# A change to a kernel

A Trainium2 kernel in raw Bass. Each change is traced through the code before it is run; then its result is given, and at the end why.

## The inputs

From the reference program:

~~~python
D_MODEL = 1024
BATCH = 1
SEQ = 512
DEPTH = 1
DEC_BATCH = 8
DEC_SEQ = 1
PAST_LEN = 1024
PAGE_SIZE = 128
N_META = 16
N_HEADS = 8
HEAD_DIM = 64
ATTN_WIDTH = N_HEADS * HEAD_DIM
N_IDX_HEADS = 8
IDX_DIM = 64
TOPK_MAX = 256
N_BUCKETS = 32
MAX_DISTANCE = 128
POOL_WINDOWS = (2, 4, 8, 16)
POOL_GROUPS = 4
POOL_WIDTH = D_MODEL // 2
POOL_GROUP_DIM = POOL_WIDTH // POOL_GROUPS
POOL_STATE = 15
N_EXPERTS = 32
TOP_EXPERTS = 4
D_EXPERT = D_MODEL
SWIGLU_LIMIT = 7.0
SWIGLU_ALPHA = 1.702
MOE_BLOCK = 64
Q_BLOCK = 128
EPS = 1e-6
SEG_WIDTHS = (ATTN_WIDTH, ATTN_WIDTH, ATTN_WIDTH, N_IDX_HEADS * IDX_DIM, IDX_DIM, N_IDX_HEADS, POOL_WIDTH, D_MODEL, D_MODEL)
IN_WIDTH = sum(SEG_WIDTHS)
kernel_name = 'dsa_pool_moe_hybrid_step'
_drawn_inputs = setup_inputs
def setup_inputs(seed: int = 0) -> dict:
    key = jax.random.key(seed)
    ks = jax.random.split(key, 24)
    f32 = jnp.float32
    n_pages = PAST_LEN // PAGE_SIZE
    n_used = DEC_BATCH * n_pages
    n_pool = n_used + n_used // 4
    def nrm(k, shape, scale):
        return jax.random.normal(k, shape, f32) * scale
    return {
        'x_prompt': nrm(ks[0], (BATCH, SEQ, D_MODEL), 1.0),
        'x_sample': nrm(ks[1], (DEC_BATCH, DEC_SEQ, D_MODEL), 1.0),
        'cache_k': nrm(ks[2], (DEPTH, n_pool, PAGE_SIZE, N_HEADS, HEAD_DIM), 1.0),
        'cache_v': nrm(ks[3], (DEPTH, n_pool, PAGE_SIZE, N_HEADS, HEAD_DIM), 1.0),
        'cache_kidx': nrm(ks[4], (DEPTH, n_pool, PAGE_SIZE, IDX_DIM), 1.0),
        'state_pool': nrm(ks[5], (DEPTH, DEC_BATCH, POOL_STATE, POOL_WIDTH), 1.0),
        'page_table': jax.random.permutation(ks[6], n_pool)[:n_used].reshape(DEC_BATCH, n_pages).astype(jnp.int32),
        'meta_tokens': nrm(ks[7], (N_META, D_MODEL), 1.0),
        'rel_bias': nrm(ks[8], (N_BUCKETS, N_HEADS), 0.5),
        'g_mix': 1.0 + nrm(ks[9], (DEPTH, D_MODEL), 0.05),
        'w_in': nrm(ks[10], (DEPTH, D_MODEL, IN_WIDTH), D_MODEL ** -0.5),
        'w_pool_mix': nrm(ks[11], (DEPTH, POOL_GROUPS, POOL_GROUP_DIM, POOL_GROUP_DIM), POOL_GROUP_DIM ** -0.5),
        'pool_scale': 1.0 + nrm(ks[12], (DEPTH, POOL_WIDTH), 0.05),
        'w_br_attn': nrm(ks[13], (DEPTH, ATTN_WIDTH, D_MODEL), ATTN_WIDTH ** -0.5),
        'w_br_pool': nrm(ks[14], (DEPTH, POOL_WIDTH, D_MODEL), POOL_WIDTH ** -0.5),
        'w_out': nrm(ks[15], (DEPTH, D_MODEL, D_MODEL), D_MODEL ** -0.5),
        'g_ffn': 1.0 + nrm(ks[16], (DEPTH, D_MODEL), 0.05),
        'w_router': nrm(ks[17], (DEPTH, D_MODEL, N_EXPERTS), D_MODEL ** -0.5),
        'b_router': nrm(ks[18], (DEPTH, N_EXPERTS), 0.01),
        'w_gate_up': nrm(ks[19], (DEPTH, N_EXPERTS, D_MODEL, 2 * D_EXPERT), D_MODEL ** -0.5),
        'b_gate_up': nrm(ks[20], (DEPTH, N_EXPERTS, 2 * D_EXPERT), 0.01),
        'w_down': nrm(ks[21], (DEPTH, N_EXPERTS, D_EXPERT, D_MODEL), D_EXPERT ** -0.5),
        'b_down': nrm(ks[22], (DEPTH, N_EXPERTS, D_MODEL), 0.01),
        'g_final': 1.0 + nrm(ks[23], (D_MODEL,), 0.05),
    }
def setup_inputs(seed=0):
    import zlib
    import numpy as np
    out = dict(_drawn_inputs(seed))
    spreads = {}
    factors = {'b_gate_up': 8.0, 'b_down': 8.0}
    for name, (base, spread) in spreads.items():
        noise = np.random.default_rng([zlib.crc32(name.encode()), seed]).standard_normal(out[name].shape)
        drawn = base * np.exp(spread * noise) if base else spread * noise
        out[name] = jnp.asarray(drawn.astype(out[name].dtype))
    for name, factor in factors.items():
        out[name] = (out[name] * factor).astype(out[name].dtype)
    return out
~~~

## The kernel

This version passes the check below. Parts that the changes do not touch are left out, as marked.

~~~python
from contextlib import ExitStack
import concourse.bass as bass
import numpy as np
from concourse import mybir
F32 = mybir.dt.float32
BF16 = mybir.dt.bfloat16
I32 = mybir.dt.int32
U32 = mybir.dt.uint32
ALU = mybir.AluOpType
ACT = mybir.ActivationFunctionType
AX = mybir.AxisListType
POOL = mybir.EngineType.Pool
SP = mybir.EngineType.SP
P = 128
D = 1024
KD = D // P
META, SEQ, NS = 16, 512, 8
NP_ = META + SEQ
NT = NP_ + NS
HALF = NT // 2
NQ = NT - META
HQ = NQ // 2
NTILE = 5
# ... lines 24 to 34 left out
NE, TOPE = 32, 4
CAP = 96
SLOTS = 128
GRP = 32
PASSES = -(-NQ // CAP)
SELS = NE + 1
ROUNDS = 3
SEG = 512
# ... lines 43 to 48 left out
RING = 4096
KEYS = [META + P * (t + 1) for t in range(QT)]
TROWS = [P, P, P, P, NS]
# ... lines 52 to 55 left out
def build_step(nc, xT, xnat, consts, g_mix, w_mt, w_v, w_mix, pool_scale, w_bra, w_brp, w_out,
# ... lines 57 to 60 left out
    with ctx:
        def sb(name, shape, dt=F32):
            return ctx.enter_context(nc.sbuf_tensor(name, shape, dt))
# ... lines 64 to 67 left out
        y_acc = dram("y_acc", (NQ + CAP, D))
        h_rows = dram("h_rows", (NQ + CAP, D))
        wi_row = dram("wi_row", (NS, H))
        W6 = sb("weight_ring", [P, 6 * RING])
        X1 = sb("region_x1", [P, KD * NT])
        X2 = sb("region_x2", [P, KD * NT])
        KI = sb("region_ki", [P, NT])
        WR = sb("region_w", [P, 4 * 1024])
# ... lines 76 to 83 left out
        mq = sb("mq", [2, 32])[:, :]
        mq4 = sb("mq4", [2, P])[:, :]
        dnew = sb("dnew", [32, 2, 32])[:, :, :]
        bias_new = sb("bias_new", [P, 1])[:, :]
        idx_i = [sb(f"idx_i{n}", [P, 1], I32) for n in range(2)]
        cnt_i = sb("cnt_i", [1, 8], I32)
        pt_sb = sb("pt_sb", [1, NS * NPAGE], I32)
        choices = sb("choices", [P, NTILE * SELS * 3])
        with ExitStack() as early:
            HR, QK, QI, VN = [early.enter_context(nc.sbuf_tensor(name, [P, n], F32)) for name, n in
# ... lines 94 to 99 stand in the diff
            n = int(np.prod(shape))
            v = region[:, at:at + n]
            names = "abcd"[:len(shape)]
            if len(shape) == 1:
                return v
            return v.rearrange(f"p ({' '.join(names)}) -> p {' '.join(names)}", **dict(zip(names[1:], shape[1:])))
        def slot(n):
            return n * RING
        ident = cst[:, C_ID:C_ID + P]
        tri = cst[:, C_TRI:C_TRI + P]
        iota96 = cst[:, C_IOTA:C_IOTA + CAP]
        iota_e = cst[:, C_EXP:C_EXP + NE]
# ... lines 112 to 169 left out
        gfin = part(WR, D, D)
# ... lines 171 to 174 left out
        rt_g = part(WR, 3648, NTILE, NE)
        rt_e = part(WR, 3808, NTILE, 8)
        rt_w = part(WR, 3848, NTILE, TOPE)
        rt_br = part(WR, 3872, NE)
        rt_cnt = part(WR, 3904, NE)
# ... lines 180 to 187 stand in the diff
        b_rows = part(XR, 2176 + 8 * SEG, ROUNDS * SEG)
        b_wide = part(XR, 2176 + 11 * SEG, ROUNDS, SEG)
        hTe = part(XR, 1280, KD, CAP)
        iota_b = part(XR, 2048, SLOTS)
        gate_t = [part(XR, 2176 + 4 * SEG * n, SEG) for n in range(2)]
# ... lines 193 to 200 stand in the diff
        psc_sb = small(8, 4)
        wi_nat = small(12, 40).rearrange("p (t h) -> p t h", h=H)
        wcol = small(52)
# ... lines 204 to 209 left out
        rms2 = small(194, 5)
        eps_t = small(200)
        sum4 = small(201, 5)
        gcol = [small(206 + n) for n in range(2)]
        spare = small(208)
        unused = [small(209 + n) for n in range(2)]
        top_v = part(WR, 3936, NTILE, 8)
        top_i = part(WR, 3976, NTILE, 8).bitcast(U32)
        PS = ctx.enter_context(nc.psum_tensor("PS", [P, 8, 512], F32))
        PSF = PS[:, :, :].rearrange("p a b -> p (a b)")
        def bank(n, w=512, at=0):
            return PSF[:, 512 * n + at:512 * n + at + w]
        PB = [PS[:, 0:2, :], PS[:, 2:4, :]]
        GB = [PS[:, 2 * n:2 * n + 2, :] for n in range(4)]
        AB = [PSF[:, 4 * 512:6 * 512], PSF[:, 6 * 512:8 * 512]]
        SB_ = [PSF[:, 0:1024], PSF[:, 6 * 512:8 * 512]]
        PTB = [bank(2), bank(3)]
        RX = bank(1)
        SS = PS[:, 4:6, :]
        PTR = [PSF[32 * n:32 * n + META, 5 * 512:5 * 512 + P] for n in range(2)]
        L_g = [bank(4, 256), bank(5, 256)]
        L_n = [bank(6, 1)[0:32], bank(7, 1)[0:32]]
        O_g = [bank(5), bank(6)]
        AO = [bank(4), bank(5)]
# ... lines 234 to 247 stand in the diff
        kv_full = [sem(f"kv_full{n}") for n in range(2)]
        r_full = [sem(f"ring_full{n}") for n in range(6)]
        gath = [sem(f"gathered{n}") for n in range(2)]
        x_full = [sem(f"x_full{n}") for n in range(4)]
        yf_full = [sem(f"yf_full{n}") for n in range(NTILE)]
        scat = [sem(f"scattered{n}") for n in range(2)]
# ... lines 254 to 275 left out
        def _(sp):
# ... lines 277 to 360 left out
            for t in range(NTILE):
                sp.dma_start(xn(t)[0:TROWS[t]], xnat[t * P:t * P + TROWS[t]]).then_inc(S["xn_in"], 16)
# ... lines 363 to 366 left out
            sp.dma_start(gfin, g_final.partition_broadcast(P)).then_inc(S["late_in"], 16)
            sp.dma_start(rt_br, b_router.partition_broadcast(P)).then_inc(S["late_in"], 16)
            for n, t in enumerate(WO_ORDER):
                sp.wait_ge(S["dve_taken"], KD + n + 1)
                sp.dma_start(y_acc[t * P:t * P + TROWS[t]], xn(t)[0:TROWS[t]]).then_inc(S["acc_init"], 16)
                sp.wait_ge(S["hf_done"], n + 1)
                sp.dma_start(h_rows[t * P:t * P + TROWS[t]], hf(t)[0:TROWS[t]]).then_inc(S["acc_init"], 16)
            for c in range(2):
# ... lines 375 to 381 stand in the diff
                with sp.Fori(first, NE) as e:
                    sp.wait_ge(S["round_done"], (b * NE + e - 1) * ROUNDS + 1)
                    ring_load(0, e)
                    sp.wait_ge(S["round_done"], (b * NE + e - 1) * ROUNDS + 2)
                    ring_load(2, e)
                    sp.wait_ge(S["round_done"], (b * NE + e - 1) * ROUNDS + 3)
                    ring_load(1, e)
                    ring_load(3, e)
                    sp.wait_ge(S["b_wide_done"], b * NE + e)
                    bias_load(e)
                    for c in range(2):
                        sp.wait_ge(S["down_done"], (b * NE + e - 1) * 2 + c + 1)
                        ring_load(4 + c, e)
# ... lines 395 to 409 stand in the diff
            n = [0]
            po.memset(ones[:, :], 1.0).then_inc(S["ones_set"], 1)
            po.memset(eps_t, EPS).then_inc(S["eps_set"], 1)
# ... lines 413 to 489 left out
            for i, (t, h) in enumerate(HEADS):
# ... lines 491 to 495 left out
                back = 512 - META - P * t
# ... lines 497 to 500 left out
            link(po, po.memset(zrow[0:CAP], 0.0), "po_step", n)
            for a in range(2):
                po.dma_start(y_acc[NQ:NQ + CAP, 512 * a:512 * a + 512], zrow[0:CAP]).then_inc(scat[a], 16)
                po.wait_ge(scat[a], 16)
                po.dma_start(h_rows[NQ:NQ + CAP, 512 * a:512 * a + 512], zrow[0:CAP]).then_inc(S["zero_rows"], 16)
            po.wait_ge(S["zero_rows"], 32)
            po.wait_ge(S["acc_init"], 16 * 2 * NTILE)
            def gather(b, e, u):
                po.wait_ge(S["idx_ready"], b * SELS + e + 1)
                po.sem_inc(S["pool_may"], 1)
# ... lines 511 to 537 stand in the diff
        def _(act):
            def take(j, dst, src, func=ACT.Copy, scale=1.0):
                act.wait_ge(S["proj_done"], j + 1)
                return nc.scalar.activation(dst, src, func, scale=scale)
# ... lines 542 to 547 left out
            for k in range(KD):
                if k % 2 == 0:
                    act.wait_ge(x_full[k // 2], 16)
                act.activation(sq[:, k, :], x_in[:, k, :], ACT.Square).then_inc(S["sq_done"], 1)
# ... lines 552 to 612 left out
            def pt_out(i):
# ... lines 614 to 619 left out
                rest, out = (PTR[i % 2], pt_r[i % 4]) if t == 3 else (PTB[i % 2][:, full:full + P], pt[i % 4][:, full:full + P])
# ... lines 621 to 625 left out
            for i, (t, h) in enumerate(HEADS):
                w = KEYS[t]
                act.wait_ge(S["lgp_done"], i + 1)
                act.activation(lg[i % 4][:, 0:w], lg[i % 4][:, 0:w], ACT.Exp, bias=nmax[:, i:i + 1], scale=-1.0,
                               accum_out=esum[:, i:i + 1]).then_inc(S["exp_done"], 1)
# ... lines 631 to 644 left out
            for n, t in enumerate(WO_ORDER):
# ... lines 646 to 650 left out
                act.activation(hf(t)[0:r], xn(t)[0:r], ACT.Square, accum_out=rms[0:r, t:t + 1]).then_inc(S["row_ms"], 1)
                act.wait_ge(S["row_ms"], 2 * n + 1)
                act.activation(rms[0:r, t:t + 1], rms[0:r, t:t + 1], ACT.Sqrt, bias=eps_t[0:r], scale=1.0 / D).then_inc(S["row_ms"], 1)
# ... lines 654 to 657 left out
            act.activation(rt_w, rt_w, ACT.Exp).then_inc(S["sel_ready"], 1)
            def hTe_out(n):
# ... lines 660 to 698 stand in the diff
        def _(pe):
            used = [0]
# ... lines 701 to 1010 left out
            def pick(n, e, u):
                pe.wait_ge(S["cmp_ready"], n)
                for t in range(NTILE):
                    mm = pe.matmul(bank(6, 6, 400 + 8 * u), cmpm[u][:, t, :], gx[:, t, bass.ds(e, 1), :].rearrange("p a x -> p (a x)"),
                                   start=(t == 0), stop=(t == NTILE - 1))
                mm.then_inc(S["slot_ready"], 1)
            def pick_rows_first():
                pe.wait_ge(S["cmp_ready"], 1)
# ... lines 1019 to 1024 stand in the diff
                for t in range(NTILE):
                    mm = pe.matmul(bank(RANK, 3, 200), cmpm[0][:, t, :], gx[:, t, 0, 3:6], start=(t == 0), stop=(t == NTILE - 1))
                mm.then_inc(S["gate_picked"], 1)
            def turn_rows(n, half, u):
                pe.wait_ge(gath[u], half * 16)
                for k in range(KD):
                    mm = pe.transpose(bank(5 + k // 4, CAP, CAP * (k % 4)), xg[u][0:CAP, P * k:P * k + P], ident[0:CAP, 0:CAP])
                mm.then_inc(S["xt_ready"], 1)
            def weights(c):
                return W6[:, slot(c):slot(c + 1)].rearrange("p (k x) -> p k x", k=KD)
            w_dn = W6[:, slot(4):slot(6)].rearrange("p (k x) -> p k x", k=KD)
            def gu_round(out, units, ks=range(KD)):
                for k in ks:
                    for j, (c, g) in enumerate(units):
                        mm = pe.matmul(out[GRP * j:GRP * j + GRP], hTe[:, k, GRP * g:GRP * g + GRP], weights(c)[:, k, :], start=(k == 0), stop=(k == KD - 1))
                if k == KD - 1:
                    mm.then_inc(S["round_done"], 1)
            def down_wide(ks):
                for k in ks:
                    for j, (q, g) in enumerate(((0, 0), (0, 1), (0, 2), (1, 2))):
                        pe.matmul(bank(3)[GRP * j:GRP * j + GRP], actT[:, k, GRP * g:GRP * g + GRP], w_dn[:, k, 512 * q:512 * q + 512],
                                  start=(k == 0), stop=(k == KD - 1))
            def down_rest(ks):
                for k in ks:
                    for j, (q, g) in enumerate(((2, 0), (2, 1), (3, 0), (3, 1))):
# ... lines 1050 to 1119 stand in the diff
            n = [0]
            L = lambda ins: link(dve, ins, "dve_step", n)
            dve.wait_ge(S["gmix_in"], 16)
            for k in range(KD):
                if k % 2 == 0:
                    dve.wait_ge(x_full[k // 2], 16)
                dve.tensor_scalar(xw[:, k, :], x_in[:, k, :], gmix_sb[:, k:k + 1], None, ALU.mult).then_inc(S["xg_done"], 1)
                if k % 2:
                    dve.wait_ge(S["sq_done"], k + 1)
                    if k == 1:
                        dve.tensor_tensor(ss, sq[:, 0, :], sq[:, 1, :], ALU.add).then_inc(S["sq_sum"], 1)
# ... lines 1131 to 1253 left out
            def find(n):
# ... lines 1255 to 1265 left out
                if t == 4:
                    L(ins)
                    ins = dve.tensor_tensor(rt_m[:, 4, :], rt_m[:, 4, :], valid.broadcast_to([P, NE]), ALU.mult)
# ... lines 1269 to 1310 left out
            def gates():
# ... lines 1312 to 1319 left out
                dve.tensor_reduce(rt_g, rt_eg.rearrange("p t k e -> p t e k"), AX.X, ALU.add).then_inc(S["g_ready"], 1)
                dve.wait_ge(S["g_ready"], 1)
                L(dve.tensor_copy(gx[:, :, 0:NE, 3], rt_g))
                L(dve.tensor_tensor(rt_eg[:, :, 1, :], rt_g, gx[:, :, 0:NE, 3], ALU.subtract))
                L(dve.tensor_copy(gx[:, :, 0:NE, 4], rt_eg[:, :, 1, :]))
                dve.tensor_tensor(gx[:, :, 0:NE, 5], rt_eg[:, :, 1, :], gx[:, :, 0:NE, 4], ALU.subtract).then_inc(S["gx_ready"], 1)
                dve.wait_ge(S["acc_init"], 16 * 2 * NTILE)
                dve.memset(b_rows, 0.0).then_inc(S["zero_late"], 1)
                dve.memset(act_t[1][64:P], 0.0).then_inc(S["zero_late"], 1)
                dve.wait_ge(S["gate_picked"], 1)
# ... lines 1330 to 1335 stand in the diff
            def slot_rows(nsel, u, gate=False):
                dve.wait_ge(S["slot_ready"], nsel)
                sl = bank(6, 6, 400 + 8 * u)
                dve.scalar_tensor_tensor(out=unused[u][0:CAP], in0=trash[0:CAP], scalar=sl[0:CAP, 2:3], in1=trash[0:CAP], op0=ALU.mult, op1=ALU.subtract)\
                    .then_inc(S["unused_done"], 1)
                if gate:
                    dve.tensor_reduce(gcol[u], sl[:, 3:6], AX.X, ALU.add).then_inc(S["gcol_set"], 1)
                dve.wait_ge(S["unused_done"], 2 * nsel - 1)
                dve.scalar_tensor_tensor(out=unused[u][0:CAP], in0=sl[0:CAP, 1:2], scalar=-float(P), in1=unused[u][0:CAP], op0=ALU.mult, op1=ALU.add)\
                    .then_inc(S["unused_done"], 1)
                dve.wait_ge(S["unused_done"], 2 * nsel)
# ... lines 1347 to 1424 stand in the diff
            fin_row(NTILE - 1)
def constants():
# ... lines 1427 to 1430 left out
    c[:, C_IOTA:C_IOTA + CAP] = np.arange(CAP)
# ... lines 1432 to 1516 left out
~~~

## The check

Each version is built for the chip and then run in the instruction-level simulator with its race detector on. The run must end, and the outputs must be finite and agree with the reference within bounds. A version can fail by a data race, a semaphore race, a deadlock, NaN or inf, wrong values, a read of memory that it has not written, or a refusal by the build. The simulator fills memory that was never written with NaN and refuses most reads of bytes that still belong to an earlier tile.

## Change 1, to the kernel above

~~~diff
--- before.py
+++ after.py
@@ -94,6 +94,10 @@
                               (("region_h", KD * NT), ("region_qk", 8 * NT), ("region_qi", 4 * NT), ("region_v", NTILE * AW))]
         XR = sb("region_experts", [P, 2176 + 14 * SEG])
         actT = sb("act_turned", [P, KD, CAP])
+        iota_row = sb("iota_row", [P, P])[:, :]
+        idx_f = sb("idx_f", [P, 1])[:, :]
+        warm = sb("warm", [P, 1])[:, :]
+        idx_t = sb("idx_t", [P, NTILE])[:, :]
         def rows_of(t):
             return slice(META + P * t, META + P * t + TROWS[t])
         def part(region, at, *shape):
@@ -180,8 +184,8 @@
         rt_before = part(X1, 3 * D, NTILE + 1, NE)
         posv = part(X1, 4 * D, NTILE, SELS)
         gx = choices[:, :].bitcast(BF16).rearrange("p (t e x) -> p t e x", t=NTILE, e=SELS)
-        gT = part(X2, 700, NTILE, P)
-        bd_sb = part(X2, 1340, D)
+        back = part(X2, 700, NTILE, P)
+        y_last = part(X2, 1340, D)
         xg = [part(X1, D * n, D) for n in range(2)]
         ysc = [part(X1, D * (2 + n), D) for n in range(2)]
         cmpm = [part(XR, NTILE * SLOTS // 2 * n, NTILE * SLOTS // 2).bitcast(BF16).rearrange("p (t s) -> p t s", t=NTILE) for n in range(2)]
@@ -193,8 +197,8 @@
         up_t = [part(XR, 2176 + 4 * SEG * n + SEG, SEG) for n in range(2)]
         sg_t = [part(XR, 2176 + 4 * SEG * n + 2 * SEG, SEG) for n in range(2)]
         act_t = [part(XR, 2176 + 4 * SEG * n + 3 * SEG, SEG) for n in range(2)]
-        yf = part(W6, 0, NTILE, D)
-        junk = part(W6, slot(2), D)
+        yf = [part(W6, D * t, D) if t < 4 else part(W6, slot(2), D) for t in range(NTILE)]
+        junk = part(W6, slot(2) + D, D)
         def small(at, n=1):
             return smalls[:, at:at + n]
         gmix_sb = small(0, 8)
@@ -234,14 +238,14 @@
         names = """Lqk_done acc_done acc_init actT_ready act_full act_taken all_added ao_scaled ao_taken
         as_ready attn_s_done b_mult b_rows_in b_wide_done bd_in bias_in biased causal_done clamp_done
         cmp_ready cnt_ready cst_in dots_ready down_done dve_step dve_taken eps_set exp_done exps_done fin_gb
-        fin_rs fin_sq fin_y gT_done gT_turned g_ready gate_picked gated gb_ready gcol_set gmix_in gx_ready
+        fin_rs fin_sq fin_y back_ready gT_done gT_turned g_ready gate_picked gated gb_ready gcol_set gmix_in gx_ready
         hTe_ready h_done hfT_ready hfT_taken hf_done idx_ready kidx_in kinew_set kvu late_in lgp_done lgs_done
         log_taken m_done m_ready mask_done mb_done mb_ready mq_done mxT_ready nmax_s og_ready om_done ones_set
         out_done po_step pool_done pool_may pool_pad proj_done psT_ready ps_norm pt_ready pt_taken ptz_done
         pv_pair rank_ready relu_done rms_set round_done router_ready row_ms rsumT_ready rsum_set s_ready
         sel_ready sidx_taken sig_done slot5_set slot_ready slots_moved small_in smask_done sq_done sq_sum
         ss_ready stT_in strip_in sums_ready turned unused_done up_full vnew_in vtail_out warm_set wblk_done
-        wcol_in wiT_in wi_out wo0_in wo1_in wv_in xg_done xn_in xt_ready y_ready zero_late zero_rows zi_set
+        wcol_in wiT_in wi_out wo0_in wo1_in wv_in xg_done xn_in xt_ready y_ready y_rest zero_late zero_rows zi_set
         zq_done zq_zero ztmp_in""".split()
         S = {n: sem(n) for n in names}
         w_full = [sem(f"w_full{n}") for n in range(4)]
@@ -375,7 +379,7 @@
                 ring_load(c, 0)
             sp.wait_ge(S["acc_init"], 16 * 2 * NTILE)
             sp.wait_ge(S["hfT_ready"], NTILE)
-            sp.dma_start(bd_sb[0:NE], b_down).then_inc(S["bd_in"], 16)
+            sp.dma_start(y_last[CAP:P], b_down).then_inc(S["bd_in"], 16)
             sp.wait_ge(S["zero_late"], 1)
             bias_load(0)
             def experts(b, first):
@@ -395,15 +399,17 @@
             experts(0, 1)
             sp.wait_ge(S["cnt_ready"], 1)
             most = sp.value_load(cnt_i[0:1, 0:1], min_val=0, max_val=NQ)
-            with sp.Fori(1, PASSES) as b:
-                with sp.If(b * CAP < most):
-                    experts(b, 0)
+            with sp.If(CAP < most):
+                with sp.Fori(1, PASSES) as b:
+                    with sp.If(b * CAP < most):
+                        experts(b, 0)
             sp.wait_ge(S["all_added"], 1)
+            sp.wait_ge(S["round_done"], (NE - 1) * ROUNDS + 2)
             for t in range(NTILE):
-                sp.dma_start(yf[0:TROWS[t], t, :], y_acc[t * P:t * P + TROWS[t]]).then_inc(yf_full[t], 16)
+                sp.dma_start(yf[t][0:TROWS[t]], y_acc[t * P:t * P + TROWS[t]]).then_inc(yf_full[t], 16)
             for t in range(NTILE):
                 sp.wait_ge(S["fin_y"], t + 1)
-                sp.dma_start(o_y[t * P:t * P + TROWS[t]], yf[0:TROWS[t], t, :]).then_inc(S["out_done"], 16)
+                sp.dma_start(o_y[t * P:t * P + TROWS[t]], yf[t][0:TROWS[t]]).then_inc(S["out_done"], 16)
             sp.wait_ge(S["out_done"], 16 * (4 + NTILE))
         @block.gpsimd
         def _(po):
@@ -511,27 +517,36 @@
                 po.indirect_dma_start(xg[u][0:CAP], None, h_rows, bass.IndirectOffsetOnAxis(ap=idx_i[u][0:CAP, :], axis=0),
                                       bounds_check=NQ - 1, oob_is_err=False)\
                     .then_inc(gath[u], 16)
-            def experts(b):
+            def pair(b, i, first=False, last=False):
+                for u in range(2):
+                    e = i * 2 + u
+                    gather(b, e + 1, 1 - u)
+                    if u == 0:
+                        po.wait_ge(scat[1], (b * (NE // 2) + i + (1 if first else 0)) * 16)
+                    else:
+                        po.wait_ge(scat[0], (b * (NE // 2) + i + 2) * 16)
+                    if last and u == 1:
+                        continue
+                    po.wait_ge(S["y_ready"], b * NE + e + 2)
+                    po.sem_inc(S["pool_may"], 1)
+                    po.indirect_dma_start(y_acc, bass.IndirectOffsetOnAxis(ap=idx_i[u][0:CAP, :], axis=0),
+                                          ysc[u][0:CAP], None, compute_op=ALU.add).then_inc(scat[u], 16)
+            def experts(b, first=False):
                 gather(b, 0, 0)
-                with po.Fori(0, NE // 2) as i:
-                    for u in range(2):
-                        e = i * 2 + u
-                        gather(b, e + 1, 1 - u)
-                        if u == 0:
-                            po.wait_ge(scat[1], (b * (NE // 2) + i + 1) * 16)
-                        else:
-                            po.wait_ge(scat[0], (b * (NE // 2) + i + 2) * 16)
-                        po.wait_ge(S["y_ready"], b * NE + e + 2)
-                        po.sem_inc(S["pool_may"], 1)
-                        po.indirect_dma_start(y_acc, bass.IndirectOffsetOnAxis(ap=idx_i[u][0:CAP, :], axis=0),
-                                              ysc[u][0:CAP], None, compute_op=ALU.add).then_inc(scat[u], 16)
-                po.wait_ge(scat[1], (b * (NE // 2) + NE // 2 + 1) * 16)
-            experts(0)
+                with po.Fori(0, NE // 2 - 1 if first else NE // 2) as i:
+                    pair(b, i, first)
+                if not first:
+                    po.wait_ge(scat[1], (b * (NE // 2) + NE // 2) * 16)
+            def last_pair():
+                pair(0, NE // 2 - 1, True, True)
+            experts(0, True)
             po.wait_ge(S["cnt_ready"], 1)
             most = po.value_load(cnt_i[0:1, 0:1], min_val=0, max_val=NQ)
-            with po.Fori(1, PASSES) as b:
-                with po.If(b * CAP < most):
-                    experts(b)
+            last_pair()
+            with po.If(CAP < most):
+                with po.Fori(1, PASSES) as b:
+                    with po.If(b * CAP < most):
+                        experts(b)
             po.wait_ge(S["cnt_ready"], 1)
             po.memset(spare, 0.0).then_inc(S["all_added"], 1)
         @block.scalar
@@ -660,39 +675,52 @@
                 act.wait_ge(S["xt_ready"], n)
                 act.activation(hTe.rearrange("p (a k) s -> p a (k s)", a=2), PS[:, 5:7, 0:4 * CAP], ACT.Copy).then_inc(S["hTe_ready"], 1)
             tA = bank(7).rearrange("p (k s) -> p k s", k=4)
-            def experts(b):
+            def pair(b, i, first=False, last=False):
+                for u in range(2):
+                    e = i * 2 + u
+                    ne = b * NE + e
+                    act.wait_ge(S["clamp_done"], ne * 2 + 1)
+                    act.activation(sg_t[0], gate_t[0], ACT.Sigmoid, scale=1.702).then_inc(S["sig_done"], 1)
+                    act.wait_ge(S["turned"], ne * 2 + 1)
+                    act.activation(actT[:, 0:4, :], tA[:, :, 0:CAP], ACT.Copy)
+                    act.activation(actT[:, 4:8, 64:CAP], tA[:, :, CAP:SLOTS], ACT.Copy).then_inc(S["actT_ready"], 1)
+                    act.wait_ge(S["clamp_done"], ne * 2 + 2)
+                    act.activation(sg_t[1][0:64], gate_t[1][0:64], ACT.Sigmoid, scale=1.702).then_inc(S["sig_done"], 1)
+                    if last and u == 1:
+                        act.activation(warm, eps_t, ACT.Sqrt)
+                    act.wait_ge(S["turned"], ne * 2 + 2)
+                    act.activation(actT[:, 4:8, 0:64], tA[:, :, 0:64], ACT.Copy).then_inc(S["actT_ready"], 1)
+                    hTe_out(b * SELS + e + 2)
+                    if last and u == 1:
+                        act.wait_ge(S["down_done"], ne * 2 + 2)
+                        act.activation(y_last[0:CAP, 0:512], bank(3)[0:CAP], ACT.Copy)
+                        act.activation(y_last[0:64, 768:D], bank(4, 256)[64:SLOTS], ACT.Copy).then_inc(S["y_ready"], 1)
+                        continue
+                    act.wait_ge(scat[u], (b * (NE // 2) + i + (1 if u == 0 or first else 0)) * 16)
+                    act.wait_ge(S["down_done"], ne * 2 + 2)
+                    act.activation(ysc[u][0:CAP, 0:512], bank(3)[0:CAP], ACT.Copy)
+                    act.activation(ysc[u][64:CAP, 512:D], bank(3)[CAP:SLOTS], ACT.Copy)
+                    act.activation(ysc[u][0:64, 512:768], bank(4, 256)[0:64], ACT.Copy)
+                    act.activation(ysc[u][0:64, 768:D], bank(4, 256)[64:SLOTS], ACT.Copy).then_inc(S["y_ready"], 1)
+            def experts(b, first=False):
                 hTe_out(b * SELS + 1)
-                with act.Fori(0, NE // 2) as i:
-                    for u in range(2):
-                        e = i * 2 + u
-                        ne = b * NE + e
-                        act.wait_ge(S["clamp_done"], ne * 2 + 1)
-                        act.activation(sg_t[0], gate_t[0], ACT.Sigmoid, scale=1.702).then_inc(S["sig_done"], 1)
-                        act.wait_ge(S["turned"], ne * 2 + 1)
-                        act.activation(actT[:, 0:4, :], tA[:, :, 0:CAP], ACT.Copy)
-                        act.activation(actT[:, 4:8, 64:CAP], tA[:, :, CAP:SLOTS], ACT.Copy).then_inc(S["actT_ready"], 1)
-                        act.wait_ge(S["clamp_done"], ne * 2 + 2)
-                        act.activation(sg_t[1][0:64], gate_t[1][0:64], ACT.Sigmoid, scale=1.702).then_inc(S["sig_done"], 1)
-                        act.wait_ge(S["turned"], ne * 2 + 2)
-                        act.activation(actT[:, 4:8, 0:64], tA[:, :, 0:64], ACT.Copy).then_inc(S["actT_ready"], 1)
-                        hTe_out(b * SELS + e + 2)
-                        act.wait_ge(scat[u], (b * (NE // 2) + i + 1) * 16)
-                        act.wait_ge(S["down_done"], ne * 2 + 2)
-                        act.activation(ysc[u][0:CAP, 0:512], bank(3)[0:CAP], ACT.Copy)
-                        act.activation(ysc[u][64:CAP, 512:D], bank(3)[CAP:SLOTS], ACT.Copy)
-                        act.activation(ysc[u][0:64, 512:768], bank(4, 256)[0:64], ACT.Copy)
-                        act.activation(ysc[u][0:64, 768:D], bank(4, 256)[64:SLOTS], ACT.Copy).then_inc(S["y_ready"], 1)
+                with act.Fori(0, NE // 2 - 1 if first else NE // 2) as i:
+                    pair(b, i, first)
+            def last_pair():
+                pair(0, NE // 2 - 1, True, True)
             act.sem_inc(S["y_ready"], 1)
-            experts(0)
+            experts(0, True)
             act.wait_ge(S["cnt_ready"], 1)
             most = act.value_load(cnt_i[0:1, 0:1], min_val=0, max_val=NQ)
-            with act.Fori(1, PASSES) as b:
-                with act.If(b * CAP < most):
-                    experts(b)
+            last_pair()
+            with act.If(CAP < most):
+                with act.Fori(1, PASSES) as b:
+                    with act.If(b * CAP < most):
+                        experts(b)
             for t in range(NTILE):
                 r = TROWS[t]
                 act.wait_ge(S["fin_gb"], t + 1)
-                act.activation(junk[0:r], yf[0:r, t, :], ACT.Square, accum_out=rms2[0:r, t:t + 1]).then_inc(S["fin_sq"], 1)
+                act.activation(junk[0:r], yf[t][0:r], ACT.Square, accum_out=rms2[0:r, t:t + 1]).then_inc(S["fin_sq"], 1)
                 act.wait_ge(S["fin_sq"], t + 1)
                 act.activation(rms2[0:r, t:t + 1], rms2[0:r, t:t + 1], ACT.Sqrt, bias=eps_t[0:r], scale=1.0 / D).then_inc(S["fin_rs"], 1)
         @block.tensor
@@ -1019,6 +1047,11 @@
                 for t in range(NTILE):
                     mm = pe.matmul(bank(6, 3, 400), cmpm[0][:, t, :], gx[:, t, 0, 0:3], start=(t == 0), stop=(t == NTILE - 1))
                 mm.then_inc(S["slot_ready"], 1)
+            def turn_gates():
+                pe.wait_ge(S["g_ready"], 1)
+                for t in range(4):
+                    pe.matmul(bank(2, P, P * t)[CAP:P], rt_g[:, t, :], ident, start=True, stop=True)
+                pe.matmul(bank(7, P)[CAP:P], rt_g[:, 4, :], ident, start=True, stop=True).then_inc(S["gT_turned"], 1)
             def pick_gates_first():
                 pe.wait_ge(S["gx_ready"], 1)
                 pe.matmul(bank(RANK, NE, NE * NTILE), ones[:, :], rt_before[:, NTILE, :], start=True, stop=True)
@@ -1050,70 +1083,76 @@
                         mm = pe.matmul(bank(4, 256)[GRP * j:GRP * j + GRP], actT[:, k, GRP * g:GRP * g + GRP], w_dn[:, k, 256 * q:256 * q + 256],
                                        start=(k == 0), stop=(k == KD - 1))
                 mm.then_inc(S["down_done"], 1)
+            def pair(b, i, first=False, last=False):
+                for u in range(2):
+                    e = i * 2 + u
+                    ne = b * NE + e
+                    pe.wait_ge(r_full[0], (ne + 1) * 16)
+                    pe.wait_ge(r_full[1], (ne + 1) * 16)
+                    pe.wait_ge(S["hTe_ready"], b * SELS + e + 1)
+                    gu_round(bank(0), ((0, 0), (0, 1), (0, 2), (1, 2)))
+                    pick(b * SELS + e + 2, e + 1, 1 - u)
+                    pe.wait_ge(r_full[2], (ne + 1) * 16)
+                    pe.wait_ge(r_full[3], (ne + 1) * 16)
+                    gu_round(bank(1), ((2, 0), (2, 1), (2, 2), (3, 2)))
+                    rest = ((1, 0), (1, 1), (3, 0), (3, 1))
+                    gu_round(bank(2), rest, range(6))
+                    pe.wait_ge(S["act_full"], ne * 2 + 1)
+                    for k in range(4):
+                        mm = pe.transpose(bank(7, P, P * k), act_t[0][:, P * k:P * k + P], ident)
+                    mm.then_inc(S["turned"], 1)
+                    gu_round(bank(2), rest, range(6, KD))
+                    pe.wait_ge(S["actT_ready"], ne * 2 + 1)
+                    pe.wait_ge(S["y_ready"], ne + 1)
+                    pe.wait_ge(r_full[4], (ne + 1) * 16)
+                    down_wide(range(4))
+                    down_rest(range(4))
+                    pe.wait_ge(S["act_full"], ne * 2 + 2)
+                    for k in range(4):
+                        mm = pe.transpose(bank(7, P, P * k), act_t[1][:, P * k:P * k + P], ident)
+                    mm.then_inc(S["turned"], 1)
+                    if u == 0:
+                        turn_rows(b * SELS + e + 2, b * (NE // 2) + i + 1, 1)
+                    else:
+                        turn_rows(b * SELS + e + 2, b * (NE // 2 + 1) + i + 2, 0)
+                    pe.wait_ge(S["actT_ready"], ne * 2 + 2)
+                    pe.wait_ge(r_full[5], (ne + 1) * 16)
+                    down_wide(range(4, KD))
+                    down_rest(range(4, KD))
             def experts(b, first=False):
                 if first:
                     pick_rows_first()
+                    turn_gates()
                 else:
                     pick(b * SELS + 1, 0, 0)
                 turn_rows(b * SELS + 1, b * (NE // 2 + 1) + 1, 0)
                 if first:
                     pick_gates_first()
                     pe.wait_ge(S["zero_late"], 2)
-                with pe.Fori(0, NE // 2) as i:
-                    for u in range(2):
-                        e = i * 2 + u
-                        ne = b * NE + e
-                        pe.wait_ge(r_full[0], (ne + 1) * 16)
-                        pe.wait_ge(r_full[1], (ne + 1) * 16)
-                        pe.wait_ge(S["hTe_ready"], b * SELS + e + 1)
-                        gu_round(bank(0), ((0, 0), (0, 1), (0, 2), (1, 2)))
-                        pick(b * SELS + e + 2, e + 1, 1 - u)
-                        pe.wait_ge(r_full[2], (ne + 1) * 16)
-                        pe.wait_ge(r_full[3], (ne + 1) * 16)
-                        gu_round(bank(1), ((2, 0), (2, 1), (2, 2), (3, 2)))
-                        rest = ((1, 0), (1, 1), (3, 0), (3, 1))
-                        gu_round(bank(2), rest, range(6))
-                        pe.wait_ge(S["act_full"], ne * 2 + 1)
-                        for k in range(4):
-                            mm = pe.transpose(bank(7, P, P * k), act_t[0][:, P * k:P * k + P], ident)
-                        mm.then_inc(S["turned"], 1)
-                        gu_round(bank(2), rest, range(6, KD))
-                        pe.wait_ge(S["actT_ready"], ne * 2 + 1)
-                        pe.wait_ge(S["y_ready"], ne + 1)
-                        pe.wait_ge(r_full[4], (ne + 1) * 16)
-                        down_wide(range(4))
-                        down_rest(range(4))
-                        pe.wait_ge(S["act_full"], ne * 2 + 2)
-                        for k in range(4):
-                            mm = pe.transpose(bank(7, P, P * k), act_t[1][:, P * k:P * k + P], ident)
-                        mm.then_inc(S["turned"], 1)
-                        if u == 0:
-                            turn_rows(b * SELS + e + 2, b * (NE // 2) + i + 1, 1)
-                        else:
-                            turn_rows(b * SELS + e + 2, b * (NE // 2 + 1) + i + 2, 0)
-                        pe.wait_ge(S["actT_ready"], ne * 2 + 2)
-                        pe.wait_ge(r_full[5], (ne + 1) * 16)
-                        down_wide(range(4, KD))
-                        down_rest(range(4, KD))
+                with pe.Fori(0, NE // 2 - 1 if first else NE // 2) as i:
+                    pair(b, i, first)
+            def last_pair():
+                pair(0, NE // 2 - 1, True, True)
             experts(0, True)
             pe.wait_ge(S["cnt_ready"], 1)
             most = pe.value_load(cnt_i[0:1, 0:1], min_val=0, max_val=NQ)
-            with pe.Fori(1, PASSES) as b:
-                with pe.If(b * CAP < most):
-                    experts(b)
-            pe.wait_ge(S["g_ready"], 1)
-            for t in range(4):
-                pe.transpose(bank(2, P, P * t)[0:NE], rt_g[:, t, :], ident)
-            pe.transpose(bank(7, P)[0:NE], rt_g[:, 4, :], ident).then_inc(S["gT_turned"], 1)
+            last_pair()
+            with pe.If(CAP < most):
+                pe.wait_ge(S["y_rest"], 1)
+                with pe.Fori(1, PASSES) as b:
+                    with pe.If(b * CAP < most):
+                        experts(b)
+                pe.wait_ge(S["all_added"], 1)
             pe.wait_ge(S["bd_in"], 16)
             pe.wait_ge(S["gT_done"], 1)
+            pe.wait_ge(S["back_ready"], 1)
+            pe.wait_ge(S["y_ready"], NE + 1)
+            pe.wait_ge(S["y_rest"], 1)
             for t in range(NTILE):
-                if t == 1:
-                    pe.wait_ge(S["all_added"], 1)
                 if t == 4:
                     pe.wait_ge(S["fin_gb"], 1)
                 for a in range(2):
-                    mm = pe.matmul(GB[t % 4][0:TROWS[t], a, :], gT[0:NE, t, 0:TROWS[t]], bd_sb[0:NE, 512 * a:512 * a + 512], start=True, stop=True)
+                    mm = pe.matmul(GB[t % 4][0:TROWS[t], a, :], back[:, t, 0:TROWS[t]], y_last[:, 512 * a:512 * a + 512], start=True, stop=True)
                 mm.then_inc(S["gb_ready"], 1)
         @block.vector
         def _(dve):
@@ -1330,6 +1369,17 @@
                 dve.tensor_reduce(gcol[0], bank(RANK, 3, 200), AX.X, ALU.add).then_inc(S["gcol_set"], 1)
                 L(dve.tensor_reduce(rt_cnt[0:1, 0:1], bank(RANK, NE, NE * NTILE)[0:1], AX.X, ALU.max))
                 dve.tensor_copy(cnt_i[0:1, 0:1], rt_cnt[0:1, 0:1]).then_inc(S["cnt_ready"], 1)
+                dve.wait_ge(S["gT_turned"], 1)
+                dve.tensor_copy(back[CAP:P, 0:4, :], bank(2)[CAP:P].rearrange("p (t x) -> p t x", t=4))
+                dve.tensor_copy(back[CAP:P, 4, :], bank(7, P)[CAP:P]).then_inc(S["gT_done"], 1)
+                dve.tensor_copy(iota_row[:, 0:CAP], iota96)
+                L(dve.tensor_scalar(iota_row[:, CAP:P], iota96[:, 0:P - CAP], float(CAP), None, ALU.add))
+            def last_rows(u):
+                L(dve.tensor_tensor(idx_f[0:CAP], bank(6, 1, 400 + 8 * u)[0:CAP], unused[u][0:CAP], ALU.subtract))
+                L(dve.scalar_tensor_tensor(out=idx_t[0:CAP], in0=iota_e[0:CAP, 0:NTILE], scalar=-float(P),
+                                           in1=idx_f[0:CAP].broadcast_to([CAP, NTILE]), op0=ALU.mult, op1=ALU.add))
+                dve.tensor_tensor(back[0:CAP], iota_row[0:CAP].unsqueeze(1).broadcast_to([CAP, NTILE, P]),
+                                  idx_t[0:CAP].unsqueeze(2).broadcast_to([CAP, NTILE, P]), ALU.is_equal).then_inc(S["back_ready"], 1)
             def compare(e, u):
                 dve.tensor_tensor(cmpm[u], iota_b.unsqueeze(1).broadcast_to([P, NTILE, SLOTS]),
                                   posv[:, :, bass.ds(e, 1)].broadcast_to([P, NTILE, SLOTS]), ALU.is_equal).then_inc(S["cmp_ready"], 1)
@@ -1347,78 +1397,86 @@
                 dve.tensor_tensor(idx_i[u][0:CAP, :], sl[0:CAP, 0:1], unused[u][0:CAP], ALU.subtract).then_inc(S["idx_ready"], 1)
             def index(nsel, u):
                 slot_rows(nsel, u, gate=True)
+            def pair(b, i, first=False, last=False):
+                for u in range(2):
+                    e = i * 2 + u
+                    ne = b * NE + e
+                    dve.wait_ge(S["b_rows_in"], (ne + 1) * 16)
+                    compare(e + 1, 1 - u)
+                    dve.stream_shuffle(b_wide.rearrange("p r x -> p (r x)"), b_rows, [0] * GRP).then_inc(S["b_wide_done"], 1)
+                    dve.wait_ge(S["b_wide_done"], ne + 1)
+                    dve.wait_ge(S["round_done"], ne * ROUNDS + 1)
+                    dve.tensor_tensor(gate_t[0], bank(0), b_wide[:, 0, :], ALU.add).then_inc(S["biased"], 1)
+                    dve.wait_ge(S["biased"], ne * 4 + 1)
+                    dve.tensor_scalar(gate_t[0], gate_t[0], 7.0, None, ALU.min).then_inc(S["clamp_done"], 1)
+                    if u == 0:
+                        dve.wait_ge(scat[1], (b * (NE // 2) + i + (1 if first else 0)) * 16)
+                    else:
+                        dve.wait_ge(scat[0], (b * (NE // 2) + i + 2) * 16)
+                    index(b * SELS + e + 2, 1 - u)
+                    dve.wait_ge(S["gcol_set"], b * SELS + e + 1)
+                    dve.wait_ge(S["sig_done"], ne * 2 + 1)
+                    dve.scalar_tensor_tensor(out=gate_t[0], in0=gate_t[0], scalar=gcol[u], in1=sg_t[0], op0=ALU.mult, op1=ALU.mult)\
+                        .then_inc(S["gated"], 1)
+                    dve.wait_ge(S["round_done"], ne * ROUNDS + 2)
+                    dve.tensor_tensor(up_t[0], bank(1), b_wide[:, 1, :], ALU.add).then_inc(S["biased"], 1)
+                    dve.wait_ge(S["biased"], ne * 4 + 2)
+                    dve.tensor_scalar(up_t[0], up_t[0], 7.0, -7.0, ALU.min, ALU.max).then_inc(S["up_full"], 1)
+                    dve.wait_ge(S["gated"], ne * 2 + 1)
+                    dve.wait_ge(S["up_full"], ne * 2 + 1)
+                    dve.scalar_tensor_tensor(out=act_t[0], in0=up_t[0], scalar=1.0, in1=gate_t[0], op0=ALU.add, op1=ALU.mult)\
+                        .then_inc(S["act_full"], 1)
+                    dve.wait_ge(S["round_done"], ne * ROUNDS + 3)
+                    dve.tensor_tensor(gate_t[1][0:64], bank(2)[0:64], b_wide[0:64, 2, :], ALU.add).then_inc(S["biased"], 1)
+                    dve.wait_ge(S["biased"], ne * 4 + 3)
+                    dve.tensor_scalar(gate_t[1][0:64], gate_t[1][0:64], 7.0, None, ALU.min).then_inc(S["clamp_done"], 1)
+                    dve.tensor_tensor(up_t[1][0:64], bank(2)[64:P], b_wide[64:P, 2, :], ALU.add).then_inc(S["biased"], 1)
+                    dve.wait_ge(S["biased"], ne * 4 + 4)
+                    dve.tensor_scalar(up_t[1][0:64], up_t[1][0:64], 7.0, -7.0, ALU.min, ALU.max).then_inc(S["up_full"], 1)
+                    dve.wait_ge(S["sig_done"], ne * 2 + 2)
+                    dve.scalar_tensor_tensor(out=gate_t[1][0:64], in0=gate_t[1][0:64], scalar=gcol[u][0:64], in1=sg_t[1][0:64],
+                                             op0=ALU.mult, op1=ALU.mult).then_inc(S["gated"], 1)
+                    dve.wait_ge(S["gated"], ne * 2 + 2)
+                    dve.wait_ge(S["up_full"], ne * 2 + 2)
+                    dve.scalar_tensor_tensor(out=act_t[1][0:64], in0=up_t[1][0:64], scalar=1.0, in1=gate_t[1][0:64],
+                                             op0=ALU.add, op1=ALU.mult).then_inc(S["act_full"], 1)
+                    if last and u == 0:
+                        last_rows(1)
+                    if last and u == 1:
+                        dve.wait_ge(S["down_done"], ne * 2 + 2)
+                        dve.tensor_copy(y_last[64:CAP, 512:D], bank(3)[CAP:SLOTS])
+                        dve.tensor_copy(y_last[0:64, 512:768], bank(4, 256)[0:64]).then_inc(S["y_rest"], 1)
             def experts(b, first=False):
                 compare(0, 0)
                 if first:
                     gates()
                 else:
                     index(b * SELS + 1, 0)
-                with dve.Fori(0, NE // 2) as i:
-                    for u in range(2):
-                        e = i * 2 + u
-                        ne = b * NE + e
-                        dve.wait_ge(S["b_rows_in"], (ne + 1) * 16)
-                        compare(e + 1, 1 - u)
-                        dve.stream_shuffle(b_wide.rearrange("p r x -> p (r x)"), b_rows, [0] * GRP).then_inc(S["b_wide_done"], 1)
-                        dve.wait_ge(S["b_wide_done"], ne + 1)
-                        dve.wait_ge(S["round_done"], ne * ROUNDS + 1)
-                        dve.tensor_tensor(gate_t[0], bank(0), b_wide[:, 0, :], ALU.add).then_inc(S["biased"], 1)
-                        dve.wait_ge(S["biased"], ne * 4 + 1)
-                        dve.tensor_scalar(gate_t[0], gate_t[0], 7.0, None, ALU.min).then_inc(S["clamp_done"], 1)
-                        if u == 0:
-                            dve.wait_ge(scat[1], (b * (NE // 2) + i + 1) * 16)
-                        else:
-                            dve.wait_ge(scat[0], (b * (NE // 2) + i + 2) * 16)
-                        index(b * SELS + e + 2, 1 - u)
-                        dve.wait_ge(S["gcol_set"], b * SELS + e + 1)
-                        dve.wait_ge(S["sig_done"], ne * 2 + 1)
-                        dve.scalar_tensor_tensor(out=gate_t[0], in0=gate_t[0], scalar=gcol[u], in1=sg_t[0], op0=ALU.mult, op1=ALU.mult)\
-                            .then_inc(S["gated"], 1)
-                        dve.wait_ge(S["round_done"], ne * ROUNDS + 2)
-                        dve.tensor_tensor(up_t[0], bank(1), b_wide[:, 1, :], ALU.add).then_inc(S["biased"], 1)
-                        dve.wait_ge(S["biased"], ne * 4 + 2)
-                        dve.tensor_scalar(up_t[0], up_t[0], 7.0, -7.0, ALU.min, ALU.max).then_inc(S["up_full"], 1)
-                        dve.wait_ge(S["gated"], ne * 2 + 1)
-                        dve.wait_ge(S["up_full"], ne * 2 + 1)
-                        dve.scalar_tensor_tensor(out=act_t[0], in0=up_t[0], scalar=1.0, in1=gate_t[0], op0=ALU.add, op1=ALU.mult)\
-                            .then_inc(S["act_full"], 1)
-                        dve.wait_ge(S["round_done"], ne * ROUNDS + 3)
-                        dve.tensor_tensor(gate_t[1][0:64], bank(2)[0:64], b_wide[0:64, 2, :], ALU.add).then_inc(S["biased"], 1)
-                        dve.wait_ge(S["biased"], ne * 4 + 3)
-                        dve.tensor_scalar(gate_t[1][0:64], gate_t[1][0:64], 7.0, None, ALU.min).then_inc(S["clamp_done"], 1)
-                        dve.tensor_tensor(up_t[1][0:64], bank(2)[64:P], b_wide[64:P, 2, :], ALU.add).then_inc(S["biased"], 1)
-                        dve.wait_ge(S["biased"], ne * 4 + 4)
-                        dve.tensor_scalar(up_t[1][0:64], up_t[1][0:64], 7.0, -7.0, ALU.min, ALU.max).then_inc(S["up_full"], 1)
-                        dve.wait_ge(S["sig_done"], ne * 2 + 2)
-                        dve.scalar_tensor_tensor(out=gate_t[1][0:64], in0=gate_t[1][0:64], scalar=gcol[u][0:64], in1=sg_t[1][0:64],
-                                                 op0=ALU.mult, op1=ALU.mult).then_inc(S["gated"], 1)
-                        dve.wait_ge(S["gated"], ne * 2 + 2)
-                        dve.wait_ge(S["up_full"], ne * 2 + 2)
-                        dve.scalar_tensor_tensor(out=act_t[1][0:64], in0=up_t[1][0:64], scalar=1.0, in1=gate_t[1][0:64],
-                                                 op0=ALU.add, op1=ALU.mult).then_inc(S["act_full"], 1)
+                with dve.Fori(0, NE // 2 - 1 if first else NE // 2) as i:
+                    pair(b, i, first)
+            def last_pair():
+                pair(0, NE // 2 - 1, True, True)
             experts(0, True)
             dve.wait_ge(S["cnt_ready"], 1)
             most = dve.value_load(cnt_i[0:1, 0:1], min_val=0, max_val=NQ)
-            with dve.Fori(1, PASSES) as b:
-                with dve.If(b * CAP < most):
-                    dve.tensor_scalar(iota_b, iota_b, float(CAP), None, ALU.add).then_inc(S["slots_moved"], 1)
-                    dve.wait_ge(S["slots_moved"], b)
-                    experts(b)
+            last_pair()
+            with dve.If(CAP < most):
+                with dve.Fori(1, PASSES) as b:
+                    with dve.If(b * CAP < most):
+                        dve.tensor_scalar(iota_b, iota_b, float(CAP), None, ALU.add).then_inc(S["slots_moved"], 1)
+                        dve.wait_ge(S["slots_moved"], b)
+                        experts(b)
             def fin_row(t):
                 r = TROWS[t]
                 dve.wait_ge(S["fin_rs"], t + 1)
                 L(dve.reciprocal(rms2[0:r, t:t + 1], rms2[0:r, t:t + 1]))
-                dve.scalar_tensor_tensor(out=yf[0:r, t, :], in0=yf[0:r, t, :], scalar=rms2[0:r, t:t + 1], in1=gfin[0:r],
+                dve.scalar_tensor_tensor(out=yf[t][0:r], in0=yf[t][0:r], scalar=rms2[0:r, t:t + 1], in1=gfin[0:r],
                                          op0=ALU.mult, op1=ALU.mult).then_inc(S["fin_y"], 1)
-            dve.wait_ge(S["gT_turned"], 1)
-            dve.wait_ge(S["bd_in"], 16)
-            L(dve.tensor_copy(gT[0:NE, 0:4, :], bank(2)[0:NE].rearrange("p (t x) -> p t x", t=4)))
-            dve.tensor_copy(gT[0:NE, 4, :], bank(7, P)[0:NE]).then_inc(S["gT_done"], 1)
             for t in range(NTILE):
                 r = TROWS[t]
                 dve.wait_ge(yf_full[t], 16)
                 dve.wait_ge(S["gb_ready"], t + 1)
-                y2 = yf[0:r, t, :].rearrange("p (a b) -> p a b", a=2)
+                y2 = yf[t][0:r].rearrange("p (a b) -> p a b", a=2)
                 dve.tensor_tensor(y2, GB[t % 4][0:r], y2, ALU.add).then_inc(S["fin_gb"], 1)
                 if t:
                     fin_row(t - 1)
~~~

### Trace

1. Hunks in order.
- New SBUF `iota_row`, `idx_f`, `warm`, `idx_t`: 512+4+4+20 bytes per partition.
- `gT`, `bd_sb` become `back` (X2 700..1340) and `y_last` (1340..2364), on all 128 partitions.
- `yf` becomes a list: tiles 0-3 at W6 0..4096, tile 4 at slot 2, `junk` 1024 columns later.
- Semaphores `back_ready`, `y_rest` added.
- SP: `b_down` goes to `y_last[CAP:P]`; outer If; extra `round_done` wait.
- Pool, ACT, PE, DVE: 15 looped pairs plus `last_pair`; expert 31 is not scattered.
- PE: `turn_gates` into banks 2 and 7, partitions 96-127; the final matmul uses `back` and `y_last`.
- DVE: gate copies, `iota_row`, `last_rows`, part of `y_last`.

2. Space and operands. Growth is 540 bytes per partition, less than 1 KiB; no total can be formed. Starts at 96 with 32 partitions and at 64 with 32 or 64 partitions are quadrant starts. `turn_gates` output is 32 x 128 at column tile 96, the form `gu_round` already uses with j=3. All are legal.

3. Can scatter counts stall? Each `scat` starts at 16. Pass 0: scat[0] gains 16x16, ending at 272; scat[1] gains 15x16, ending at 256. Pool pair 0 waits scat[1] at (0+1)*16 = 16. A middle pair, i=7, waits 128. Pair 15 waits 256, then scat[0] at (15+2)*16 = 272, which expert 30's scatter supplies. Pass 1, i=0: DVE and Pool wait (16+0)*16 = 256 on scat[1]; ACT u=1 waits 256. The end of pass 1 waits (16+16)*16 = 512 = 256+256. The formulas with `1 if first else 0` agree.

4. `y_ready`: 1 from `sem_inc`, 31 from experts 0-30, 1 from `y_last`, 33 in all. PE before expert 31's down waits 32; the end waits `NE + 1` = 33. In overflow, pass 1's first down also waits 33, and PE has taken `y_rest` first. No cycle appears.

5. Is `all_added` sound with the final Pool wait skipped for `first`? `last_pair` waits scat[1] 256 at u=0 and scat[0] 272 at u=1, so all 31 scatters have landed before `po.memset(spare, 0.0)`.

6. Does loading `yf` overwrite live weights? Slot 0 serves round 1 only and slot 2 round 2 only; `rest` uses chunks 1 and 3. SP waits `round_done` at 31*3+2 = 95, the end of expert 31's second round. Slots 0 and 2 are free then, and down reads slots 4 and 5.

7. `turn_gates`: rt_g is complete at `g_ready`. Could a NaN in tile 4's idle rows spread, now that this is a true matmul? `pick` already contracts `gx`, copied from rt_g, over all 128 rows, so it had to be finite. Bank 2 is overwritten by expert 0's third round. Before it PE runs `pick(2, 1, 1)`, waiting `cmp_ready` 2; that compare follows the DVE copies out of banks 2 and 7. Bank 7's next write also waits `act_full`. Earlier readers of banks 2 and 7 are in left-out lines.

8. Values. `last_rows(1)` in trip u=0, e=30, follows `index(32, 1)`, which is the selection of expert 31. idx_f = sl0 - unused, the same expression as `idx_i`; idx_t = idx_f - 128t; comparison with 0..127 gives the one-hot row. The fill of `trash` is left out; if it points at row 520 or above, unused slots hit columns 8 and up of tile 4, and the matmul takes only `0:TROWS[t]` = 8. `iota_e` is taken as 0..31; its fill is left out. The four `y_last` blocks tile [0:96] x 1024, and the DMA fills 96-127. `back` gets 0-95 from the compare and 96-127 from the gate copies. PE waits `bd_in`, `gT_done`, `back_ready`, `y_ready`, `y_rest`.

9. ACT and DVE drain expert 31 together. ACT reads bank 3 [0:96], DVE bank 3 [96:128]; ACT bank 4 [64:128], DVE bank 4 [0:64]. The quadrants differ, and the Trainium skill's PSUM page says different quadrants of one bank may be accessed at once. No collision.

10. Final GB writes without a general `all_added`: banks 0-2 are covered by `act_full`, 3-4 by `y_ready` 33 and `y_rest`. Bank 5 and bank 6's ACT read are covered by `hTe_out(33)` preceding `y_ready` on ACT; DVE's reads of bank 6 precede `y_rest`; bank 7 is covered by `actT_ready`. Overflow adds `all_added`. That closes the end.

11. Bank 6 around `last_rows`. Its first instruction reads `bank(6, 1, 400 + 8 * u)[0:CAP]`, column 408, partitions 0-95, after DVE's `act_full` 62. Which PE writes to bank 6 can be concurrent? PE after `act_full` 62 issues four transposes into bank 7, then `turn_rows(32, 16, 1)`, whose k=4..7 write `bank(5 + k // 4, ...)` = bank 6, columns 0..383, all partitions.

12. What gates that `turn_rows`? Only `pe.wait_ge(gath[u], half * 16)` = 256. The gather waits `idx_ready` 32, incremented by the last instruction of `index(32, 1)`, which stands far before `last_rows`. `act_full` is likewise incremented before it. `back_ready` is awaited only at PE's end. So nothing orders the DVE read with PE's write to the same bank and quadrants; ACT's `hTe_out(32)` read of bank 6 is unordered with it too.

13. Did the old code keep this order? In `slot_rows` every read of `sl` precedes the `idx_ready` increment, so gather and `turn_rows` come after. The new read falls outside that chain. `pick(33, 32, 0)` waits `cmp_ready` 33 after `last_rows`, so it is no threat, and the bytes at 408 survive: columns 0..383 do not touch them. The values would be right; the hazard is the bank.

14. Likelihood of overlap: DVE's read follows the `act_full` instruction at once, while PE does eight 128-column transposes before touching bank 6. Timing favours separation, but no semaphore provides it. The skill tells authors to guard PSUM by bank and quadrant, not address.

15. Weighing: counts, values, regions and the final waits close. One unordered pair remains, DVE's read of bank 6 in `last_rows(1)` against PE's `turn_rows(32, ..., 1)`. If the detector judges order by bank, it should report a bank race there; if it judges bytes or actual overlap, the version should pass. The forecast leans to a data race, with limited confidence.

Verdict before the run: it fails with a data race (chance of passing: 45 in 100).

### Result

The version failed with a data race.

~~~text
PsumBankConflict: PSUM bank conflict (core 0): PE WRITE(PS) and the earlier DVE READ(PS) both use PSUM bank 6, partitions 0-31, and nothing orders them: the earlier instruction is DVE instruction #1023 and engine PE is only synchronized with DVE instructions through #1022.
Prior Instruction I-8861 : DVE TensorTensor out=[dt.float32@idx_f_set:[[1, 96], [1, 1]]] in=[dt.float32@PS_set+3480:[[4096, 96], [1, 1]], dt.float32@smalls_set+210:[[212, 96], [1, 1]]] op=AluOpType.subtract  update:S[dve_step]++1
Current Instruction I-6881 :  PE Matmult out=[dt.float32@PS_set+3072:[[4096, 128], [1, 96]]] in=[dt.float32@cst_set:[[667, 96], [1, 96]], dt.float32@region_x1_set+1536:[[4288, 96], [1, 128]]] start_tensor_calc=True stop_tensor_calc=True is_transpose=True tile_size=(128, 128) tile_position=(0, 0) 
~~~

## Trying a fix

Steps 11 and 12 found this fault. DVE #1023 reads offset 3480, bank 6 column 408; PE I-6881 writes offset 3072, the `k=4` transpose of `turn_rows(32, 16, 1)`. Taking the same indices from `idx_i[1]` removes the late PSUM read and leaves the gather's chain unchanged.

~~~diff
--- before.py
+++ after.py
@@ -1376,5 +1376,6 @@
                 L(dve.tensor_scalar(iota_row[:, CAP:P], iota96[:, 0:P - CAP], float(CAP), None, ALU.add))
             def last_rows(u):
-                L(dve.tensor_tensor(idx_f[0:CAP], bank(6, 1, 400 + 8 * u)[0:CAP], unused[u][0:CAP], ALU.subtract))
+                dve.wait_ge(S["idx_ready"], NE)
+                L(dve.tensor_copy(idx_f[0:CAP], idx_i[u][0:CAP, :]))
                 L(dve.scalar_tensor_tensor(out=idx_t[0:CAP], in0=iota_e[0:CAP, 0:NTILE], scalar=-float(P),
                                            in1=idx_f[0:CAP].broadcast_to([CAP, NTILE]), op0=ALU.mult, op1=ALU.add))
~~~

`last_rows` no longer touches PSUM. Its wait for 32 counts the write made by `index(32, 1)`; Pool only reads `idx_i[1]`, and DVE overwrites it only in a later pass. The int32 row numbers are small, so conversion to fp32 is exact. No space or semaphore increment is added. The count rests on the left-out code incrementing `idx_ready` once for selection 1. A second fault in the unrun final drain is the larger risk. Chance of passing: 77 in 100.

The patched version passed the check.

The run confirms that no reported hazard is left once `last_rows` takes its rows from `idx_i[1]`, and that its values hold; the patched version was not run on a chip. The patch cures the fault: the late PSUM read is gone, and the new `idx_ready` wait is on DVE's own increment. It gives up no part of the change. The printed lines show no other place to mend. That the row numbers are small rests on the left-out fill of `trash`.

## Why change 1 failed

Two engines' accesses to one PSUM bank and quadrant need an order even where their bytes are disjoint. Before the change `slot_rows` gave it: its last read of `sl` is the instruction that raises `idx_ready`, and the gather and `turn_rows` follow from that.

A run on the chip can be harmed: the Trainium skill's PSUM page says a TensorE write and a VectorE read on one bank and quadrant at once raise `PSUM_COLLISION` and mostly return wrong data. Whether they would overlap in time is not run.

The trace in hindsight. The forecast was right. Steps 11 to 13 decided it, naming the same instruction, the same `turn_rows` and the chain that the new read fell outside.

Step 14's "eight 128-column transposes" holds for what each one reads. As a count of columns written it is false for half of them: four write 128, and the four of `turn_rows` into bank 5 write 96 each, as `xg[u][0:CAP]` shows.

The result settles step 15's doubt: the check wants an order per bank and partitions, not per byte. Steps 7 and 8 rested partly on left-out lines. Step 15's "One unordered pair remains" is a miscount: by step 12 there were two, DVE's read against PE's write and against ACT's read in `hTe_out(32)`. The patched version ends both, since `last_rows` reads SBUF only.

To carry over. When a change adds a late PSUM read of a result that earlier code consumed before raising a semaphore, list the other engines' accesses to that bank in the quadrants that the read touches, whatever their columns. Check that each is ordered before the new read or, directly or through a chain of waits, after an increment raised by the read itself, or by a later compute instruction or drain of its engine.
